# A change to a kernel

A Trainium2 kernel in Tile. Each change is traced through the code before it is run; then its result is given, and at the end why.

## The inputs

From the reference program:

~~~python
D_MODEL = 1024
BATCH = 1
SEQ = 1024
DEPTH = 1
N_META = 16
D_CONV = D_MODEL
CONV_WIDTH = 31
HG_HEADS = 8
HG_DK = 128
HG_DV = D_MODEL // HG_HEADS
D_HK = HG_HEADS * HG_DK
D_HV = HG_HEADS * HG_DV
CHUNK = 64
EPS = 1e-6
SPLIT_SIZES = (D_CONV, D_CONV, D_CONV, D_HK, D_HK, D_HV, D_HV, D_MODEL, D_MODEL)
D_IN = D_CONV * 3 + D_HK * 2 + D_HV * 2 + D_MODEL * 2
kernel_name = "hybrid_conformer_hgrn2_gated_block"
_first_inputs = setup_inputs
_narrow_inputs = setup_inputs
_drawn_inputs = setup_inputs
def setup_inputs(seed: int = 0) -> dict:
    key = jax.random.key(seed)
    ks = jax.random.split(key, 16)
    f32 = jnp.float32
    nrm = lambda k, shape, s: jax.random.normal(k, shape, f32) * s
    return {
        "x": nrm(ks[0], (BATCH, SEQ, D_MODEL), 1.0),
        "meta_tokens": nrm(ks[1], (N_META, D_MODEL), 1.0),
        "norm_g": 1.0 + nrm(ks[2], (DEPTH, D_MODEL), 0.02),
        "w_in": nrm(ks[3], (DEPTH, D_MODEL, D_IN), D_MODEL ** -0.5),
        "conv_w": nrm(ks[4], (DEPTH, CONV_WIDTH, D_CONV), CONV_WIDTH ** -0.5),
        "conv_b": nrm(ks[5], (DEPTH, D_CONV), 0.02),
        "ln_g": 1.0 + nrm(ks[6], (DEPTH, D_CONV), 0.02),
        "ln_b": nrm(ks[7], (DEPTH, D_CONV), 0.02),
        "w_conv_out": nrm(ks[8], (DEPTH, D_CONV, D_MODEL), D_CONV ** -0.5),
        "lb_logits": nrm(ks[9], (DEPTH + 1, D_HK), 0.5),
        "gnorm_g": 1.0 + nrm(ks[10], (DEPTH, D_HV), 0.02),
        "w_rec_out": nrm(ks[11], (DEPTH, D_HV, D_MODEL), D_HV ** -0.5),
        "w_out": nrm(ks[12], (DEPTH, D_MODEL, D_MODEL), D_MODEL ** -0.5),
        "final_g": 1.0 + nrm(ks[13], (D_MODEL,), 0.02),
    }
def setup_inputs(seed=0):
    import zlib
    import numpy as np
    out = dict(_first_inputs(seed))
    spreads = {}
    factors = {'norm_g': 5.198,
     'conv_b': 7.996,
     'ln_g': 8.0,
     'ln_b': 8.0,
     'lb_logits': 3.279,
     'gnorm_g': 8.0,
     'final_g': 2.742}
    for name, (base, spread) in spreads.items():
        noise = np.random.default_rng([zlib.crc32(name.encode()), seed]).standard_normal(out[name].shape)
        drawn = base * np.exp(spread * noise) if base else spread * noise
        out[name] = __import__('jax').numpy.asarray(drawn.astype(out[name].dtype))
    for name, factor in factors.items():
        out[name] = (out[name] * factor).astype(out[name].dtype)
    return out
def setup_inputs(seed=0):
    out = dict(_narrow_inputs(seed))
    wider = {'ln_g': 5.31, 'ln_b': 5.58, 'gnorm_g': 4.03, 'final_g': 3.09}
    for name, times in wider.items():
        mean = out[name].mean()
        out[name] = (mean + times * (out[name] - mean)).astype(out[name].dtype)
    return out
def setup_inputs(seed=0):
    import zlib
    import numpy as np
    out = dict(_drawn_inputs(seed))
    spreads = {}
    factors = {}
    for name, (base, spread) in spreads.items():
        noise = np.random.default_rng([zlib.crc32(name.encode()), seed]).standard_normal(out[name].shape)
        drawn = base * np.exp(spread * noise) if base else spread * noise
        out[name] = __import__('jax').numpy.asarray(drawn.astype(out[name].dtype))
    for name, factor in factors.items():
        out[name] = (out[name] * factor).astype(out[name].dtype)
    return out
~~~

## The kernel

This version passes the check below. Parts that the changes do not touch are left out, as marked.

~~~python
from contextlib import ExitStack
import concourse.bass as bass
import concourse.tile as tile
from concourse import mybir
from concourse.masks import make_identity
from concourse._compat import with_exitstack
F32 = mybir.dt.float32
F32R = mybir.dt.float32r
I32 = mybir.dt.int32
U8 = mybir.dt.uint8
AF = mybir.ActivationFunctionType
ALU = mybir.AluOpType
PSUM = bass.MemoryType.PSUM
P = 128
D = 1024
KT = 8
T = 1024
NM = 16
L = T + NM
LH = 528
LX = 2 * LH
NC = 8
EPS = 1e-6
TAPS = 31
MAGIC = 1597463007.0
FB = ((0, 264, 0), (264, 264, 264), (LH + NM, 256, LH), (LH + NM + 256, 256, LH + 256))
RB = ((NM, 512, 0), (LH + NM, 512, 512))
RB0 = ((0, 512, 0), (512, 512, 512))
# ... lines 29 to 37 stand in the diff
@with_exitstack
def hybrid_kernel(ctx: ExitStack, tc: tile.TileContext, xT, xtok, wv, wp, wro, wco, wout, prm, fg, msk, out):
    nc = tc.nc
    act, dve, pe = nc.scalar, nc.vector, nc.tensor
    const = ctx.enter_context(tc.tile_pool(name="const", bufs=1))
    big = ctx.enter_context(tc.tile_pool(name="big", bufs=SLOTS))
# ... lines 44 to 46 left out
    dram = ctx.enter_context(tc.tile_pool(name="dram", bufs=1, space=bass.MemoryType.DRAM))
    first = ExitStack()
    qx = first.enter_context(tc.tile_pool(name="qx", bufs=2))
    wpool = first.enter_context(tc.tile_pool(name="wpool", bufs=3))
    def tok(c):
        return NM + c * P + (NM if c >= 4 else 0)
    def slot(name, n=LX, dt=F32, parts=P):
        return big.tile([parts, n], dt, name=name, tag="s")
    def mm_bank():
        return pmm.tile([P, 512], F32, name="mm", tag="mm")
    def hg_bank():
# ... lines 58 to 74 left out
    dve.tensor_tensor(out=lbe, in0=lbl.rearrange("p (a k) -> p a k", a=2),
                      in1=lbm.unsqueeze(1).broadcast_to([P, 2, KT]), op=ALU.subtract)
    act.activation(out=lbe, in_=lbe, func=AF.Exp)
    lbs = const.tile([P, KT], F32, name="lbs")
    dve.tensor_tensor(out=lbs, in0=lbe[:, 0, :], in1=lbe[:, 1, :], op=ALU.add)
# ... lines 80 to 83 left out
    dve.tensor_scalar(out=oml, in0=lb, scalar1=-1.0, scalar2=1.0, op0=ALU.mult, op1=ALU.add)
    def rsqrt(out_ap, ms, n, tag):
        h = small.tile([P, n], F32, name=f"rh_{tag}", tag=f"rh{n}")
        dve.tensor_scalar(out=h, in0=ms, scalar1=0.5, scalar2=None, op0=ALU.mult)
        y = small.tile([P, n], F32, name=f"ry_{tag}", tag=f"ry{n}")
        dve.tensor_scalar(out=y.bitcast(I32), in0=ms.bitcast(I32), scalar1=-0.5, scalar2=MAGIC,
                          op0=ALU.mult, op1=ALU.add)
        t = small.tile([P, n], F32, name=f"rt_{tag}", tag=f"rt{n}")
        for it in range(3):
            dve.tensor_tensor(out=t, in0=y, in1=y, op=ALU.mult)
            dve.tensor_tensor(out=t, in0=t, in1=h, op=ALU.mult)
# ... lines 95 to 100 stand in the diff
        tc.add_manual_dep(ins.ins, mark.ins.name,
                          mybir.DependencyInfo(mybir.DependencyClass.NoSync, mybir.DependencyReason.DATA),
                          reason="prefetch distance")
    def in_order(ld):
        if first_loads:
            gated(ld, first_loads[0])
        first_loads[:] = [ld]
    def split(src, hi, lo):
        act.copy(out=hi, in_=src)
        dve.tensor_tensor(out=lo, in0=src, in1=hi.bitcast(F32), op=ALU.subtract)
    def split_dma(src, hi, lo):
        act.copy(out=hi, in_=src)
        act.activation(out=lo, in_=hi.bitcast(F32), func=AF.Copy, scale=-1.0)
        nc.gpsimd.dma_start(out=lo, in_=src, accum_op=ALU.add)
    def load_w(src, n=KT * P, chain=False, cuts=None, then=None):
        raw = wpool.tile([P, n], F32, name="wraw", tag="wraw", bufs=2)
        hi = wpool.tile([P, n], F32R, name="whi", tag="whi", bufs=3)
        lo = wpool.tile([P, n], F32R, name="wlo", tag="wlo", bufs=3)
        cuts = cuts or (0, n)
        for o0, o1 in zip(cuts, cuts[1:]):
            ld = nc.sync.dma_start(out=raw[:, o0:o1], in_=src[:, o0:o1])
# ... lines 122 to 125 left out
            (split if chain else split_dma)(raw[:, o0:o1], hi[:, o0:o1], lo[:, o0:o1])
# ... lines 127 to 129 left out
        return hi, lo
# ... lines 131 to 133 left out
    def load_x(k):
        x = slot(f"x{k}")
        hi = slot(f"xhi{k}", dt=F32R)
        lo = slot(f"xlo{k}", dt=F32R)
        xs.append(x)
        xhi.append(hi)
        xlo.append(lo)
        cuts = (0, NM + 2 * P, LX) if k == 0 else (0, LX)
        for p0, p1 in zip(cuts, cuts[1:]):
            in_order(nc.sync.dma_start(out=x[:, p0:p1], in_=xT[:, k, p0:p1]))
        for p0, p1 in zip(cuts, cuts[1:]):
            act.activation(out=hi[:, p0:p1], in_=x[:, p0:p1], func=AF.Copy, scale=norm_g[:, k:k + 1])
            dve.scalar_tensor_tensor(out=lo[:, p0:p1], in0=x[:, p0:p1], scalar=norm_g[:, k:k + 1],
                                     in1=hi[:, p0:p1].bitcast(F32), op0=ALU.mult, op1=ALU.subtract)
    w_v0.append(load_w(wv[0, 0], chain=True, cuts=(0, 256, KT * P), then=lambda: load_x(0)))
    for k in range(KT):
# ... lines 150 to 155 left out
        else:
            sq = slot("sq")
            act.activation(out=sq, in_=xs[k], func=AF.Square)
            dve.tensor_tensor(out=s2, in0=s2, in1=sq, op=ALU.add)
    vmm = []
    def v_mm(ps, k, c, ws, hi, lo, pair, first, last, shared):
        whi, wlo = (w[:, (k % 4) * 256:(k % 4 + 1) * 256] for w in ws[k // 4])
        kw = {"skip_group_check": True} if shared else {}
        if c < NC:
            p0 = tok(c)
            a, b = hi[k][:, p0:p0 + P], lo[k][:, p0:p0 + P]
            pe.matmul(ps, lhsT=a, rhs=whi, start=first, stop=False, **kw)
            pe.matmul(ps, lhsT=a, rhs=wlo, start=False, stop=False, **kw)
            mm = pe.matmul(ps, lhsT=b, rhs=whi, start=False, stop=last, **kw)
        else:
            pe.matmul(ps[0:2 * NM], lhsT=pair[k], rhs=whi, start=first, stop=False, **kw)
            mm = pe.matmul(ps[0:NM], lhsT=hi[k][:, 0:NM], rhs=wlo, start=False, stop=last, **kw)
        vmm[:] = [mm]
    vm = slot("vm", D, parts=2 * NM)
    def meta_pair(hi, lo, name):
        t = const.tile([P, 2, NM], F32R, name=name)
        nc.gpsimd.tensor_copy(out=t[:, 0, :], in_=hi[:, 0:NM].bitcast(F32))
        nc.gpsimd.tensor_copy(out=t[:, 1, :], in_=lo[:, 0:NM].bitcast(F32))
        return t.rearrange("p a n -> p (a n)")
    vt = [None] * NC
    w_v1 = [load_w(wv[1, a], chain=True) for a in range(2)]
    xpair = [meta_pair(xhi[k], xlo[k], f"xpair{k}") for k in range(KT)]
    v0_banks = [mm_bank() for _ in range(4)] + [hg_bank()]
# ... lines 184 to 189 left out
    pb = hg_bank()
    for c in range(NC):
# ... lines 192 to 195 left out
    dve.tensor_scalar(out=ms[:, 0:8], in0=pb[:, 0:8], scalar1=EPS, scalar2=None, op0=ALU.add)
    dve.tensor_scalar(out=ms[0:2 * NM, 8:9], in0=pb[0:2 * NM, 8:9], scalar1=EPS, scalar2=None, op0=ALU.add)
    rtok = const.tile([P, 9], F32, name="rtok")
    rsqrt(rtok, ms, 9, "x")
    def diag_tok(r):
        dg = slot("diag", T)
# ... lines 202 to 206 left out
    def bcast_tok(dg):
        res = []
        for b in range(2):
            ps = hg_bank()
# ... lines 211 to 213 left out
    unit = [0.0]
    def v_evac(q, c, ps, scaled):
        n = P if c < NC else 2 * NM
        for a in range(2):
            src = ps[0:n, a * P:(a + 1) * P]
            h = 2 * q + a
            dst = vt[h][:, c * P:(c + 1) * P] if c < NC else vm[:, h * P:(h + 1) * P]
            if scaled:
                act.activation(out=dst, in_=src, func=AF.Copy, scale=rtok[0:n, c:c + 1])
            else:
                act.copy(out=dst, in_=src)
    for a in range(2):
        vt[a] = slot(f"v{a}", T)
    for c in range(9):
        v_evac(0, c, v0_banks[c // 2][:, (c % 2) * 256:(c % 2 + 1) * 256], True)
    def v_quarter(q, ws, hi, lo, pair, scaled):
        for a in range(2):
            vt[2 * q + a] = slot(f"v{2 * q + a}", T)
        for c in range(9):
            ps = hg_bank() if scaled and c < 2 else mm_bank()
            for k in range(KT):
                v_mm(ps[:, 0:256], k, c, ws, hi, lo, pair, k == 0, k == KT - 1, False)
                unit[0] = 0.33 if c < NC else 0.22
                yield
            v_evac(q, c, ps, scaled)
    v1 = v_quarter(1, w_v1, xhi, xlo, xpair, True)
    for _ in range(16):
# ... lines 241 to 244 left out
    pb2 = hg_bank()
    gated(pe.matmul(pb2[:, 0:NM], lhsT=ones[0:NM, :], rhs=dgm, start=True, stop=True), vmm[0])
    act.copy(out=rbc[:, 0:NM], in_=pb2[:, 0:NM])
    for b, ps in enumerate(bcast_tok(diag_tok(rtok[:, 0:8]))):
        act.copy(out=rbc[:, b * LH + NM:(b + 1) * LH], in_=ps)
        if b == 0:
            act.copy(out=rbc[:, LH:LH + NM], in_=ps[:, 512 - NM:512])
    def wslice(w, k):
        if isinstance(w, tuple):
            return w[k // 4][:, (k % 4) * P:(k % 4 + 1) * P]
        return w[:, k * P:(k + 1) * P]
    def project(w, xh, xl, blocks):
        whi, wlo = w
        for i, (o, n, dst) in enumerate(blocks):
            ps = mm_bank()
            for k in range(KT):
                a, b = wslice(whi, k), wslice(wlo, k)
                mm = pe.matmul(ps[:, 0:n], lhsT=a, rhs=xh[k][:, o:o + n], start=(k == 0), stop=False)
# ... lines 263 to 269 stand in the diff
            yield dst, n, ps
    oT_d = dram.tile([KT, P, T], F32, name="oT_d")
    TT = dve.tensor_tensor
    def halves(t, m):
        return t.rearrange("p (b two m) -> p b two m", two=2, m=m)
    def score(K, Qv, s0, s1, w):
        ps = hg_bank()
        for c in range(NC):
# ... lines 278 to 281 left out
        return ps[:, 0:48 * NC].rearrange("p (c x) -> p c x", x=48)
    def put(dst, off, data):
        n = 1
        for d in dst.shape[1:]:
            n *= d
        m = mk[:, off:off + n]
        if len(dst.shape) == 4:
            m = m.rearrange("p (a b c) -> p a b c", b=dst.shape[2], c=dst.shape[3])
        elif len(dst.shape) == 3:
            m = m.rearrange("p (a b) -> p a b", b=dst.shape[2])
        dve.copy_predicated(out=dst, mask=m, data=data)
# ... lines 293 to 296 left out
        TT(out=SP[:, :, 1], in0=Pv[:, :, 2], in1=Pv[:, :, 3], op=ALU.mult)
        TT(out=SP[:, :, 0], in0=Pv[:, :, 1], in1=SP[:, :, 1], op=ALU.mult)
        TT(out=Pn, in0=Pv[:, :, 0], in1=SP[:, :, 0], op=ALU.mult)
    def hgrn(j, Fg, K, QD):
# ... lines 301 to 303 left out
        at = slot("attn", T).rearrange("p (c t) -> p c t", c=NC)
        nc.gpsimd.memset(at, 0.0)
        ad = small.tile([P, NC, 32], F32, name="attnd")
        nc.gpsimd.memset(ad, 0.0)
        F2 = Fr.rearrange("p (j e) -> p e j", e=2)
        TT(out=QD[:, 2, :], in0=QD[:, 1, :], in1=F2[:, 1, :], op=M)
        yield
# ... lines 311 to 319 left out
        TT(out=K2[:, 0, :], in0=K2[:, 0, :], in1=Fg.rearrange("p (j e) -> p e j", e=2)[:, 1, :], op=M)
        PA = slot("PA", L)
        P2 = PA[:, 0:520]
        TT(out=P2, in0=Fg.rearrange("p (j e) -> p e j", e=2)[:, 0, :],
           in1=Fg.rearrange("p (j e) -> p e j", e=2)[:, 1, :], op=M)
        P2v = PA[:, 8:520].rearrange("p (b i) -> p i b", i=4)
        TT(out=QX4[:, 2:7:4], in0=QX4[:, 4:6], in1=P2v[:, 1:3].unsqueeze(3).broadcast_to([P, 2, 128, 2]), op=M)
        TT(out=QX4[:, 3], in0=QX4[:, 6], in1=P2v[:, 1].unsqueeze(2).broadcast_to([P, 128, 2]), op=M)
# ... lines 328 to 330 left out
        yield
        p2 = score(Kr, QX, 1, 7, 8)
        QY = qx.tile([P, 7, 256], F32, name="QY", tag="qx")
        placed.add(j)
# ... lines 335 to 348 left out
        TT(out=K8, in0=K8, in1=SP.unsqueeze(3).broadcast_to([P, 130, 3, 2]), op=M)
        P8v = P8[:, 2:130].rearrange("p (b i) -> p i b", i=4)
        TT(out=QY4[:, 2:7:4], in0=QY4[:, 4:6], in1=P8v[:, 1:3].unsqueeze(3).broadcast_to([P, 2, 32, 8]), op=M)
        TT(out=QY4[:, 3], in0=QY4[:, 6], in1=P8v[:, 1].unsqueeze(2).broadcast_to([P, 32, 8]), op=M)
        pv = p2.rearrange("p c (s b e) -> p s c b e", s=6, e=2)
        adv = ad.rearrange("p c (b i e) -> p i c b e", i=4, e=2)
        for g0, g1, i0, off in ((0, 3, 1, 384), (3, 5, 2, 576), (5, 6, 3, 704)):
            n = g1 - g0
            dve.copy_predicated(out=adv[:, i0:i0 + n], data=pv[:, g0:g1],
                                mask=mk[:, off:off + 64 * n].rearrange("p (s c b e) -> p s c b e", s=n, c=NC, e=2))
        yield
        p3 = score(Kr, QY, 1, 7, 8)
        Q = slot("Q", T)
        Qt = Q.rearrange("p (b i u) -> p i b u", i=4, u=8)
        TT(out=Qt[:, 1:4], in0=QY4[:, 1:4],
           in1=P8v[:, 0].unsqueeze(1).unsqueeze(3).broadcast_to([P, 3, 32, 8]), op=M)
# ... lines 365 to 367 left out
        suffix(P8[:, 2:130].rearrange("p (b i) -> p b i", i=4), SP2, P32)
        K32 = Kr.rearrange("p (b j u) -> p b j u", j=4, u=8)[:, :, 0:3]
        TT(out=K32, in0=K32, in1=SP2.unsqueeze(3).broadcast_to([P, 32, 3, 8]), op=M)
        dve.tensor_scalar(out=K[:, 0:8], in0=K[:, 0:8], scalar1=P8[:, 1:2], scalar2=None, op0=M)
        for g0, g1, i0, off in ((0, 3, 1, 768), (3, 5, 2, 960), (5, 6, 3, 1088)):
            put(ad[:, :, 8 * i0:8 * (i0 + g1 - g0)], off, p3[:, :, 8 * g0:8 * g1])
        for i in range(4):
            act.copy(out=at[32 * i:32 * i + 32, :, 32 * i:32 * i + 32], in_=ad[32 * i:32 * i + 32])
        yield
        off = 128
        Pm = P32
        for m in (32, 64):
            ps = hg_bank()
            if m == 32:
                for c in range(NC):
                    for hf in range(2):
# ... lines 384 to 386 left out
                for hf in range(2):
                    act.copy(out=at[hf * 64:hf * 64 + 32, :, hf * 64 + 32:hf * 64 + 64],
                             in_=ps[hf * 64:hf * 64 + 32, 0:256].rearrange("p (c t) -> p c t", c=NC))
            else:
                for c in range(NC):
# ... lines 392 to 394 left out
                act.copy(out=at[0:64, :, 64:128], in_=ps[0:64, :].rearrange("p (c t) -> p c t", c=NC))
            n = T // m
# ... lines 397 to 404 left out
            yield
        KTt = slot("KT", T)
        km = small.tile([P, 2, NM], F32, name="km")
        nc.gpsimd.tensor_copy(out=km, in_=K[:, 0:NM].unsqueeze(1).broadcast_to([P, 2, NM]))
        pk = [hg_bank(), hg_bank()]
        for c in range(NC):
            dst = pk[c // 4][:, (c % 4) * P:(c % 4 + 1) * P]
            if c < 7:
                pe.transpose(dst, Kr[:, c * P:(c + 1) * P], ident)
            else:
                pe.transpose(dst[0:2 * NM, :], km.rearrange("p a n -> p (a n)"), ident)
# ... lines 416 to 418 left out
        yield
        S = slot("S", T)
        pd = [hg_bank(), hg_bank()]
        dS = []
        for c in range(NC):
            dst = pd[c // 4][:, (c % 4) * P:(c % 4 + 1) * P]
            dS.append(dst)
            if c == 0:
                pe.matmul(dst, lhsT=KTt[0:2 * NM, 896:1024], rhs=vm[:, j * P:(j + 1) * P], start=True, stop=True)
            else:
                pe.matmul(dst, lhsT=KTt[:, (c - 1) * P:c * P], rhs=vt[j][:, (c - 1) * P:c * P],
                          start=True, stop=True)
        act.copy(out=S[:, 0:P], in_=dS[0])
        for c in range(1, NC):
            dve.scalar_tensor_tensor(out=S[:, c * P:(c + 1) * P], in0=S[:, (c - 1) * P:c * P],
                                     scalar=Pm[:, c - 1:c], in1=dS[c], op0=ALU.mult, op1=ALU.add)
        yield
        o_n = slot("on", T)
        ss = small.tile([P, NC], F32, name="ss")
        po = []
        for b in range(2):
            ps = hg_bank()
            po.append(ps)
            for c in range(4 * b, 4 * b + 4):
                dst = ps[:, (c % 4) * P:(c % 4 + 1) * P]
                pe.matmul(dst, lhsT=at[:, c, :], rhs=vt[j][:, c * P:(c + 1) * P], start=True, stop=False)
                pe.matmul(dst, lhsT=Q[:, c * P:(c + 1) * P], rhs=S[:, c * P:(c + 1) * P], start=False, stop=True)
# ... lines 446 to 449 left out
            yield
        mso = small.tile([P, NC], F32, name="mso")
        dve.tensor_scalar(out=mso, in0=ss, scalar1=1.0 / P, scalar2=EPS, op0=ALU.mult, op1=ALU.add)
        ro = small.tile([P, NC], F32, name="ro")
        rsqrt(ro, mso, NC, "o")
# ... lines 455 to 458 left out
        yield
        oT = slot("oT", T)
        for b in range(2):
            ps = hg_bank()
# ... lines 463 to 467 left out
    hh, hl, hpair = [], [], []
    h_d = dram.tile([KT, P, LX], F32, name="h_d")
    jobs = []
    def normalise():
        hs = []
        for k in range(KT + 1):
            if k < KT:
# ... lines 475 to 478 left out
                nc.gpsimd.dma_start(out=h_d[k], in_=h)
                hh.append(slot(f"hh{k}", dt=F32R))
                hl.append(slot(f"hl{k}", dt=F32R))
                act.copy(out=hh[k], in_=h)
            if k > 0:
                TT(out=hl[k - 1], in0=hs[k - 1], in1=hh[k - 1].bitcast(F32), op=ALU.subtract)
            yield
    head = {}
    placed = set()
    def f_job(j):
        def run(w):
            Fg = slot("F", L)
            K = slot("K", L)
            for blk in project(w, hh, hl, FB):
                yield
                if blk is None:
# ... lines 495 to 498 left out
                dve.tensor_scalar(out=fs, in0=fs, scalar1=oml[:, j:j + 1], scalar2=lb[:, j:j + 1],
                                  op0=ALU.mult, op1=ALU.add)
                dve.tensor_scalar(out=K[:, o:o + n], in0=fs, scalar1=-1.0, scalar2=1.0,
                                  op0=ALU.mult, op1=ALU.add)
            head[j] = (Fg, K)
        return run
    def q_job(j):
        def run(w):
            while j > 0 and j - 1 not in placed:
                step(bg)
            QD = qx.tile([P, 3, 512], F32, name="QD", tag="qx")
            for blk in project(w, hh, hl, RB):
                yield
# ... lines 512 to 519 left out
            bg.append(hgrn(j, *head.pop(j), QD))
        return run
    def v_job(q):
        def run(ws):
            if not hpair:
                hpair.extend(meta_pair(hh[k], hl[k], f"hpair{k}") for k in range(KT))
# ... lines 526 to 531 stand in the diff
        cj = slot(f"c{j}", T)
        conv[j] = cj
        dve.tensor_scalar(out=cj, in0=a[:, NM:L], scalar1=cw[:, j, TAPS - 1:TAPS], scalar2=conv_b[:, j:j + 1],
                          op0=ALU.mult, op1=ALU.add)
        cbg.append(conv_taps(j, a, cj))
    def gb_job(j):
        def run(w):
            sg = slot("glu", L)
            for blk in project(w, hh, hl, FB):
                yield
                if blk is None:
                    continue
                o, n, ps = blk
                act.activation(out=sg[:, o:o + n], in_=ps[:, 0:n], func=AF.Sigmoid)
            glu[j] = sg
        return run
    def ga_job(j):
        def run(w):
            a = glu.pop(j)
            for blk in project(w, hh, hl, FB):
                yield
                if blk is None:
                    continue
                o, n, ps = blk
                TT(out=a[:, o:o + n], in0=a[:, o:o + n], in1=ps[:, 0:n], op=ALU.mult)
            conv_start(j, a)
        return run
    def conv_taps(j, a, cj):
        for d in range(1, TAPS):
            p0 = max(NM, d)
            dst = cj[:, p0 - NM:T]
            dve.scalar_tensor_tensor(out=dst, in0=a[:, p0 - d:L - d], scalar=cw[:, j, TAPS - 1 - d:TAPS - d],
                                     in1=dst, op0=ALU.mult, op1=ALU.add)
            yield
        if j == 0:
            cs = slot("csum", T)
            nc.gpsimd.tensor_copy(out=cs, in_=cj)
            csum.append(cs)
        else:
            TT(out=csum[0], in0=csum[0], in1=cj, op=ALU.add)
        if j < NSPILL:
            nc.gpsimd.dma_start(out=c_d[j], in_=cj)
# ... lines 574 to 579 stand in the diff
                next(q[0])
                return True
            except StopIteration:
                q.pop(0)
        return False
    def drain(q):
        while step(q):
            pass
    def tick():
        count[0] += unit[0]
# ... lines 590 to 596 stand in the diff
        count[2] += unit[0]
        if count[2] >= SUM_GAP:
            count[2] = 0.0
            step(sbg)
    SECT = {"glu": (1, 0), "rec": (5, 7), "z": (2, 6)}
    sums = {kind: dram.tile([4, KT, P, 512], F32, name=f"sum_{kind}") for kind in SECT}
    def blk(kind, r, h, j0, j1):
# ... lines 604 to 611 stand in the diff
            batches.append((
                ((s[0], a[1, 0]), (s[2], a[1, 0]), (s[1], a[0, 0]), (s[3], a[0, 1])),
                ((s[0], a[1, 1]), (s[2], a[0, 0])),
                ((s[1], s[0]),),
                ((s[3], s[1]),)))
        for t in range(len(batches) + 3):
            for st in range(4):
# ... lines 619 to 637 stand in the diff
        nc.gpsimd.tensor_copy(out=mk[:, i * 576:(i + 1) * 576], in_=mf)
    nrm = normalise()
    for i, _ in enumerate(v1):
        if i % 6 == 0:
            next(nrm, None)
    for _ in nrm:
        pass
    def execute(job):
        fn, w = job
        for _ in fn(w):
            tick()
    pending = None
    for srcs, fn in jobs:
        ws = [load_w(s) for s in srcs]
        if pending is not None:
# ... lines 653 to 700 stand in the diff
        return hh[k + 4][:, 0:LH], hl[k + 4][:, 0:LH]
    def b22(k):
        return hh[k + 4][:, LH:LX], hl[k + 4][:, LH:LX]
    def t7(k):
        return hh[k][:, LH:LX], hl[k][:, LH:LX]
    def tcomb(i):
        return lambda k: (tt[i][k][:, 0], tt[i][k][:, 1])
    parity = [0]
    def strassen(m0, cols, put):
        if len(cols) == 1:
            parity[0] ^= 1
            alloc = [(mm_bank, hg_bank)[parity[0]]]
        else:
            alloc = [mm_bank, hg_bank]
        C = range(len(cols))
        def product(i, ps, mov, start=True):
            whi, wlo = take(m0 + i)
            for c, (o, n) in enumerate(cols):
                for k in range(4):
                    a, b = whi[:, k * P:(k + 1) * P], wlo[:, k * P:(k + 1) * P]
                    xh, xl = (m[:, o:o + n] for m in mov(k))
                    mm = pe.matmul(ps[c], lhsT=a, rhs=xh, start=start and k == 0, stop=False, skip_group_check=True)
                    if i == 0 and c == 0 and k == 0:
                        marks.append(mm)
                    pe.matmul(ps[c], lhsT=a, rhs=xl, start=False, stop=False, skip_group_check=True)
                    pe.matmul(ps[c], lhsT=b, rhs=xh, start=False, stop=k == 3, skip_group_check=True)
                    unit[0] = 3 * n / 2400.0
                    yield
        def banks():
            return [alloc[c]()[:, 0:n] for c, (o, n) in enumerate(cols)]
# ... lines 731 to 733 left out
        yield from product(0, X, b11)
# ... lines 735 to 738 left out
        yield from product(1, W, tcomb(6))
        for c in C:
            TT(out=v[c], in0=v[c], in1=W[c], op=ALU.subtract)
        yield from product(2, X, b21, False)
# ... lines 743 to 745 left out
        yield from product(3, Y, t7)
        w = tmp()
        for c in C:
            TT(out=w[c], in0=v[c], in1=Y[c], op=ALU.add)
        Z = banks()
        yield from product(4, Z, tcomb(5))
        for c in C:
            TT(out=w[c], in0=w[c], in1=Z[c], op=ALU.add)
            put(3, c, w[c])
        yield from product(5, Y, tcomb(4), False)
        u = tmp()
        for c in C:
            TT(out=u[c], in0=v[c], in1=Y[c], op=ALU.add)
            put(2, c, u[c])
        yield from product(6, Z, b22, False)
# ... lines 761 to 768 stand in the diff
    grec_d = dram.tile([KT, P, T], F32, name="grec_d")
    def glu_unit(j):
        def run(m0):
            a = slot("glu", L)
            neg = {}
            def put(q, c, src):
                if q < 2:
                    if q == 0:
                        dst = a[:, c * 264:(c + 1) * 264]
                    else:
                        dst = a[:, LH:LH + 248] if c == 0 else a[:, LH + 248:L]
                        src = src[:, NM:264] if c == 0 else src
                    act.activation(out=dst, in_=src, func=AF.Sigmoid)
                    if q == 1:
                        low = neg[c][:, NM:264] if c == 0 else neg[c]
                        dve.scalar_tensor_tensor(out=dst, in0=low, scalar=-1.0, in1=dst, op0=ALU.mult, op1=ALU.mult)
                elif q == 2:
                    dst = a[:, c * 264:(c + 1) * 264]
                    dve.scalar_tensor_tensor(out=dst, in0=src, scalar=-1.0, in1=dst, op0=ALU.mult, op1=ALU.mult)
                else:
                    neg[c] = src
            yield from strassen(m0, ((0, 264), (264, 264)), put)
            conv_start(j, a)
        return run
    def gate_unit(dst1, dst2, j, with_o):
        def run(m0):
            if with_o:
                oT = slot("oT2", T)
                gated(nc.sync.dma_start(out=oT, in_=oT_d[j]), marks[-1])
            def put(q, c, src):
                b = slice((q % 2) * 512, (q % 2 + 1) * 512)
                if q < 2:
                    dst = work("g1") if q == 0 else src
# ... lines 802 to 808 stand in the diff
                    act.activation(out=src, in_=src, func=AF.Sigmoid, scale=-1.0)
                    nc.scalar.dma_start(out=dst2[j][:, b], in_=src)
            yield from strassen(m0, ((NM, 512),), put)
        return run
    def add_pair(kind, j, fn):
        units.append((len(pieces), fn))
# ... lines 815 to 820 stand in the diff
            pieces.extend([src[:, 0:512], src[:, 512:1024]])
    def take_tile(m):
        a, b = take(m), take(m + 1)
        return (a[0], b[0]), (a[1], b[1])
# ... lines 825 to 834 stand in the diff
        for j in range(NSPILL):
            cj = slot(f"cr{j}", T)
            gated(nc.gpsimd.dma_start(out=cj, in_=c_d[j]), marks[-1])
            conv[j] = cj
    def ro_evac(j, o, n, ps, sm):
        TT(out=sm[o // 512], in0=sm[o // 512], in1=ps, op=ALU.mult)
        nc.gpsimd.dma_start(out=grec_d[j][:, o:o + n], in_=sm[o // 512])
    def load_halves(src, name):
        res = []
        for b in range(2):
            t = work(name)
# ... lines 846 to 871 stand in the diff
            w = take_tile(m0)
            sm = load_halves(gmr_d[j], "gr")
            for blk in project(w, rh, rl, RB0):
                yield
                if blk is not None:
                    o, n, ps = blk
                    ro_evac(j, o, n, ps, sm)
# ... lines 879 to 881 left out
    def ln_stats():
        s = csum.pop()
        pm = []
        for b in range(2):
            ps = hg_bank()
            pe.matmul(ps, lhsT=inv, rhs=s[:, b * 512:(b + 1) * 512], start=True, stop=True)
            pm.append(ps)
        vs = slot("vs", T)
        for j in range(KT):
            for b in range(2):
                cb = conv[j][:, b * 512:(b + 1) * 512]
                TT(out=cb, in0=cb, in1=pm[b], op=ALU.subtract)
            if j == 0:
                act.activation(out=vs, in_=conv[j], func=AF.Square)
            else:
                sq = slot("lsq", T)
                act.activation(out=sq, in_=conv[j], func=AF.Square)
                TT(out=vs, in0=vs, in1=sq, op=ALU.add)
        lnr.append(vs)
    def ln_var():
        vs = lnr.pop()
        pv = hg_bank()
        for c in range(NC):
            pe.matmul(pv[:, c:c + 1], lhsT=vs[:, c * P:(c + 1) * P], rhs=inv[:, 0:1], start=True, stop=True)
        mv = const.tile([P, NC], F32, name="mv")
        dve.tensor_scalar(out=mv, in0=pv[:, 0:NC], scalar1=EPS, scalar2=None, op0=ALU.add)
        rv = const.tile([P, NC], F32, name="rv")
        rsqrt(rv, mv, NC, "ln")
# ... lines 910 to 912 left out
    def ln_apply():
        pr = lnr
        for j in range(KT):
            for b in range(2):
                cb = conv[j][:, b * 512:(b + 1) * 512]
# ... lines 918 to 924 stand in the diff
            ch.append(hi)
            cl.append(lo)
    mh, ml = [], []
    def co_unit(j):
        def run(m0):
            w = take_tile(m0)
            sm = load_halves(gmc_d[j], "gc")
            gr = load_halves(grec_d[j], "gd")
            hi = slot(f"mh{j}", T, F32R)
            lo = slot(f"ml{j}", T, F32R)
            for blk in project(w, ch, cl, RB0):
                yield
# ... lines 937 to 939 left out
                b, bs = o // 512, slice(o, o + n)
                TT(out=sm[b], in0=sm[b], in1=ps, op=ALU.mult)
                TT(out=gr[b], in0=gr[b], in1=sm[b], op=ALU.add)
                split(gr[b], hi[:, bs], lo[:, bs])
            mh.append(hi)
            ml.append(lo)
        return run
    def simple(fn):
        def run(m0):
            fn()
# ... lines 950 to 972 stand in the diff
        if j == LN_AT + 3:
            add_plain([], simple(ln_var))
        if j == LN_AT + 4:
            add_plain([], simple(ln_bcast))
# ... lines 977 to 984 stand in the diff
    fgt = slot("fgt", T)
    gated(nc.sync.dma_start(out=fgt, in_=fg), marks[-2])
    wo = []
    for k in range(KT):
        if k < 3:
            his, los = [[half(n, n, 7, F32R) for _ in range(2)] for n in ("wh", "wl")]
# ... lines 991 to 997 stand in the diff
    def out_mm(ps, c, bs, k):
        a, l = mh[k][:, c * P:(c + 1) * P], ml[k][:, c * P:(c + 1) * P]
        b, o = bs.start // 512, bs.start % 512
        whi, wlo = (w[b][:, o:o + bs.stop - bs.start] for w in wo[k])
        pe.matmul(ps, lhsT=a, rhs=whi, start=(k == 0), stop=False)
        pe.matmul(ps, lhsT=a, rhs=wlo, start=False, stop=False)
        pe.matmul(ps, lhsT=l, rhs=whi, start=False, stop=(k == KT - 1))
    xt, yj, fs = {}, {}, {}
    halves2 = (slice(0, 512), slice(512, 1024))
    def residual(ps, c, b, bs):
        TT(out=xt[c][:, bs], in0=xt[c][:, bs], in1=ps, op=ALU.add)
        act.activation(out=yj[c][:, bs], in_=xt[c][:, bs], func=AF.Square, accum_out=fs[c][:, b:b + 1])
        if c == NC - 1:
            TT(out=xt[c][:, bs], in0=xt[c][:, bs], in1=fgt[:, bs], op=ALU.mult)
    def finish(c):
        fm = small.tile([P, 1], F32, name="fm")
        TT(out=fm, in0=fs[c][:, 0:1], in1=fs[c][:, 1:2], op=ALU.add)
        if c == NC - 1:
            TT(out=fm, in0=fm, in1=fs[c][:, 2:3], op=ALU.add)
        dve.tensor_scalar(out=fm, in0=fm, scalar1=1.0 / D, scalar2=EPS, op0=ALU.mult, op1=ALU.add)
        fr = small.tile([P, 1], F32, name="fr")
        rsqrt(fr, fm, 1, "f")
        for b in range(2):
            bs = slice(b * 512, (b + 1) * 512)
            if c < NC - 1:
                dve.scalar_tensor_tensor(out=yj[c][:, bs], in0=xt[c][:, bs], scalar=fr, in1=fgt[:, bs],
                                         op0=ALU.mult, op1=ALU.mult)
            else:
                dve.tensor_scalar(out=yj[c][:, bs], in0=xt[c][:, bs], scalar1=fr, scalar2=None, op0=ALU.mult)
            nc.sync.dma_start(out=out[c * P:(c + 1) * P, bs], in_=yj[c][:, bs])
    for c in range(NC):
        xt[c] = slot("xt", D)
        gated(nc.gpsimd.dma_start(out=xt[c], in_=xtok[c * P:(c + 1) * P, :]), marks[-1])
# ... lines 1031 to 1034 left out
        if c == 1:
            ps = {(e, b): mm_bank() for e in range(2) for b in range(2)}
# ... lines 1037 to 1045 left out
        pieces = halves2 if c < NC - 1 else (slice(0, 512), slice(512, 768), slice(768, 1024))
        for b, bs in enumerate(pieces):
            ps = hg_bank() if c % 4 < 2 or b == 0 else mm_bank()
            ps = ps[:, 0:bs.stop - bs.start]
            for k in range(KT):
                out_mm(ps, c, bs, k)
            residual(ps, c, b, bs)
        finish(c)
def block_masks():
    import numpy as np
    s = (np.arange(P) % 32).reshape(P, 1, 1, 1, 1)
    c = np.zeros((1, 1, NC, 1, 1), int)
# ... lines 1058 to 1062 left out
    for js in ((0, 0, 0), (1, 2), (1,)):
        q = np.array(js).reshape(1, len(js), 1, 1, 1)
        parts.append((s // 2 == 4 * b + q + c + z))
    for js in ((0, 0, 0), (1, 2), (1,)):
        q = np.array(js).reshape(1, 1, len(js), 1)
        parts.append(s[..., 0] // 8 == q + np.zeros((1, NC, 1, 8), int))
    return np.concatenate([p.reshape(P, -1) for p in parts], axis=1).astype(np.float32)
def kernel(x, meta_tokens, norm_g, w_in, conv_w, conv_b, ln_g, ln_b, w_conv_out,
# ... lines 1071 to 1081 left out
    def col(v):
        return A(v).reshape(KT, P).T
# ... lines 1084 to 1086 left out
    arrays = {
        "xT": np.concatenate([full[:LH], full[LH - NM:]], axis=0).T.reshape(KT, P, LX).transpose(1, 0, 2),
        "xtok": x0,
        "wv": wi.reshape(2, 4, P, 4, 256).transpose(3, 0, 2, 1, 4).reshape(4, 2, P, 1024),
        "wp": others,
        "wro": tiles(A(w_rec_out)[0]),
        "wco": tiles(A(w_conv_out)[0]),
        "wout": A(w_out)[0].reshape(KT, P, D),
        "prm": np.concatenate(
            [col(v[0]) for v in (norm_g, conv_b, ln_g, ln_b, gnorm_g)]
            + [col(A(lb_logits)[0]), col(A(lb_logits)[1]),
               cw.T.reshape(KT, P, TAPS).transpose(1, 0, 2).reshape(P, KT * TAPS)], axis=1),
# ... lines 1099 to 1103 left out
    for name, a in arrays.items():
        a = np.ascontiguousarray(a)
        feed[f"in_{name}_dram"] = a
        aps.append(nc.dram_tensor(f"in_{name}_dram", a.shape, mybir.dt.from_np(a.dtype), kind="ExternalInput").ap())
# ... lines 1108 to 1112 left out
~~~

## The check

Each version is built for the chip and then run in the instruction-level simulator with its race detector on. The run must end, and the outputs must be finite and agree with the reference within bounds. A version can fail by a data race, a semaphore race, a deadlock, NaN or inf, wrong values, a read of memory that it has not written, or a refusal by the build. The simulator fills memory that was never written with NaN and refuses most reads of bytes that still belong to an earlier tile. Tile gives a tile its slot at its first write; tiles of one tag take their slots in the order in which the code first writes them, while other ready work may be reordered; a deadlock over slots is found when the kernel is built.

## Change 1, to the kernel above

~~~diff
--- before.py
+++ after.py
@@ -29,9 +29,10 @@
 SLOTS = 35
 NSPILL = 6
 HG_GAP = 1.85
-CONV_RATE = 0.57
-SUM_GAP = 3.6
-GLU_OVER = 15
+CONV_RATE = 0.6
+SUM_GAP = 2.6
+GLU_OVER = 14
+EARLY_RATE = 0.36
 LN_AT = 3
 LOADS_AHEAD = 7
 SPLITS_AHEAD = 5
@@ -95,6 +96,7 @@
             dve.scalar_tensor_tensor(out=out_ap if it == 2 else y, in0=t, scalar=1.5, in1=y,
                                      op0=ALU.subtract, op1=ALU.mult, reverse0=(it == 2))
     marks = []
+    last = []
     early = []
     first_loads = []
     def gated(ins, mark):
@@ -263,7 +265,7 @@
                 if i == 0 and k == 0:
                     marks.append(mm)
                 pe.matmul(ps[:, 0:n], lhsT=a, rhs=xl[k][:, o:o + n], start=False, stop=False)
-                pe.matmul(ps[:, 0:n], lhsT=b, rhs=xh[k][:, o:o + n], start=False, stop=(k == KT - 1))
+                last[:] = [pe.matmul(ps[:, 0:n], lhsT=b, rhs=xh[k][:, o:o + n], start=False, stop=(k == KT - 1))]
                 unit[0] = 3 * n / 2400.0
                 if k < KT - 1:
                     yield None
@@ -526,6 +528,7 @@
             yield from v_quarter(q, ws, hh, hl, hpair, False)
         return run
     conv = [None] * KT
+    c_d = dram.tile([KT, P, T], F32, name="c_d")
     csum = []
     glu = {}
     def conv_start(j, a):
@@ -574,6 +577,7 @@
         yield
     bg, cbg = [], []
     count = [0.0, 0.0, 0.0]
+    rate = [EARLY_RATE]
     def step(q):
         while q:
             try:
@@ -590,7 +594,7 @@
         if count[0] >= HG_GAP:
             count[0] = 0.0
             step(bg)
-        count[1] += CONV_RATE * unit[0]
+        count[1] += rate[0] * unit[0]
         while count[1] >= 1.0:
             count[1] -= 1.0
             step(cbg)
@@ -604,8 +608,8 @@
         return wp[SECT[kind][r], j0:j1, :, h * 512:(h + 1) * 512].rearrange("j p n -> p j n")
     def weight_sums():
         batches = []
-        for kind, j0, j1 in (("rec", 0, 2), ("glu", 1, 3), ("rec", 2, 4), ("glu", 3, 5), ("rec", 4, 6),
-                             ("glu", 5, 8), ("rec", 6, 8), ("z", 0, 2), ("z", 2, 4),
+        for kind, j0, j1 in (("rec", 0, 2), ("glu", 3, 5), ("rec", 2, 4), ("rec", 4, 6), ("glu", 5, 8),
+                             ("rec", 6, 8), ("z", 0, 2), ("z", 2, 4),
                              ("z", 4, 6), ("z", 6, 8)):
             s = [sums[kind][i, j0:j1].rearrange("j p n -> p j n") for i in range(4)]
             a = {(r, h): blk(kind, r, h, j0, j1) for r in range(2) for h in range(2)}
@@ -619,19 +623,52 @@
                 if 0 <= t - st < len(batches):
                     for dst, src in batches[t - st][st]:
                         if st == 0:
-                            nc.sync.dma_start(out=dst, in_=src)
+                            gated(nc.sync.dma_start(out=dst, in_=src), last[0])
                         else:
-                            nc.gpsimd.dma_start(out=dst, in_=src, accum_op=ALU.add)
+                            gated(nc.gpsimd.dma_start(out=dst, in_=src, accum_op=ALU.add), last[0])
                         yield
     sbg = [weight_sums()]
+    tt = {4: [], 5: [], 6: []}
+    def h_sums():
+        for k in range(4):
+            ha, hb = slot("ha"), slot("hb")
+            gated(nc.sync.dma_start(out=ha, in_=h_d[k]), last[0])
+            gated(nc.sync.dma_start(out=hb, in_=h_d[k + 4]), last[0])
+            b1, b2 = ha[:, 0:LH], ha[:, LH:LX]
+            b3, b4 = hb[:, 0:LH], hb[:, LH:LX]
+            TT(out=b1, in0=b1, in1=b2, op=ALU.subtract)
+            TT(out=b4, in0=b1, in1=b4, op=ALU.add)
+            TT(out=b3, in0=b4, in1=b3, op=ALU.subtract)
+            for i, src in ((6, b4), (5, b1), (4, b3)):
+                t = slot(f"t{i}_{k}", dt=F32R).rearrange("p (a n) -> p a n", a=2)
+                split_dma(src, t[:, 0], t[:, 1])
+                tt[i].append(t)
+            yield
+    def drained():
+        drain(bg)
+        yield
+    def h_last():
+        for k in range(4):
+            t = slot("t7")
+            nc.sync.dma_start(out=t[:, 0:LH], in_=h_d[k][:, LH:LX])
+            nc.sync.dma_start(out=t[:, LH:LX], in_=h_d[k + 4][:, LH:LX])
+            TT(out=t[:, 0:LH], in0=t[:, LH:LX], in1=t[:, 0:LH], op=ALU.subtract)
+            split_dma(t[:, 0:LH], hh[k][:, LH:LX], hl[k][:, LH:LX])
     for j in range(NC):
         jobs.append(([wp[4, j]], f_job(j)))
         jobs.append(([wp[3, j]], q_job(j)))
         if j in (1, 3):
             q = j // 2 + 2
             jobs.append(([wv[q, 0], wv[q, 1]], v_job(q)))
-    jobs.append(([wp[1, 0]], gb_job(0)))
-    jobs.append(([wp[0, 0]], ga_job(0)))
+        if j == 4:
+            jobs.append(([wp[1, 0]], gb_job(0)))
+            jobs.append(([wp[0, 0]], ga_job(0)))
+    for j in (1, 2):
+        jobs.append(([wp[1, j]], gb_job(j)))
+        jobs.append(([wp[0, j]], ga_job(j)))
+        if j == 1:
+            jobs.append(([], lambda w: drained()))
+            jobs.append(([], lambda w: h_sums()))
     for i in range(2):
         mf = slot("mf", 576)
         nc.gpsimd.dma_start(out=mf, in_=msk[:, i * 576:(i + 1) * 576])
@@ -653,48 +690,31 @@
             execute(pending)
         pending = (fn, ws[0] if len(ws) == 1 else ws)
     execute(pending)
-    drain(bg)
     drain(sbg)
     first.close()
+    rate[0] = CONV_RATE
     hp = ctx.enter_context(tc.tile_pool(name="hp", bufs=6, reuse_waits="tile"))
     def half(name, tag, bufs, dt=F32):
         return hp.tile([P, 512], dt, name=name, tag=tag, bufs=bufs)
     def work(name="e"):
-        return half(name, "e", 6)
+        return half(name, "e", 7)
     units, pieces = [], []
     raws, splits = [], []
+    on_dve = set()
     def take(m):
         while len(raws) < min(m + LOADS_AHEAD, len(pieces)):
-            raw = half("wr", "wr", 6)
+            raw = half("wr", "wr", 5)
             nc.sync.dma_start(out=raw, in_=pieces[len(raws)])
             raws.append(raw)
         while len(splits) < min(m + SPLITS_AHEAD, len(pieces)):
             hi = half("wh", "wh", 7, F32R)
             lo = half("wl", "wl", 7, F32R)
-            split_dma(raws[len(splits)], hi, lo)
+            (split if len(splits) in on_dve else split_dma)(raws[len(splits)], hi, lo)
             raws[len(splits)] = None
             splits.append((hi, lo))
         w = splits[m]
         splits[m] = None
         return w
-    tt = {4: [], 5: [], 6: []}
-    def h_sums():
-        for k in range(4):
-            ha, hb = slot("ha"), slot("hb")
-            nc.sync.dma_start(out=ha, in_=h_d[k])
-            nc.sync.dma_start(out=hb, in_=h_d[k + 4])
-            t56 = slot("t56").rearrange("p (a n) -> p a n", a=2)
-            t74 = slot("t74").rearrange("p (a n) -> p a n", a=2)
-            b11, b12, b21, b22 = ha[:, 0:LH], ha[:, LH:LX], hb[:, 0:LH], hb[:, LH:LX]
-            TT(out=t56[:, 0], in0=b11, in1=b12, op=ALU.subtract)
-            TT(out=t56[:, 1], in0=t56[:, 0], in1=b22, op=ALU.add)
-            TT(out=t74[:, 0], in0=b22, in1=b12, op=ALU.subtract)
-            TT(out=t74[:, 1], in0=t56[:, 1], in1=b21, op=ALU.subtract)
-            for i, src in ((6, t56[:, 1]), (5, t56[:, 0]), (4, t74[:, 1])):
-                t = slot(f"t{i}_{k}", dt=F32R).rearrange("p (a n) -> p a n", a=2)
-                split_dma(src, t[:, 0], t[:, 1])
-                tt[i].append(t)
-            split_dma(t74[:, 0], hh[k][:, LH:LX], hl[k][:, LH:LX])
     def b11(k):
         return hh[k][:, 0:LH], hl[k][:, 0:LH]
     def b21(k):
@@ -761,8 +781,8 @@
         for c in C:
             TT(out=v[c], in0=v[c], in1=Z[c], op=ALU.add)
             put(1, c, v[c])
-    c_d = dram.tile([KT, P, T], F32, name="c_d")
-    rec_d = dram.tile([KT, P, T], F32, name="rec_d")
+    rh_d = dram.tile([KT, P, T], F32, name="rh_d")
+    rl_d = dram.tile([KT, P, T], F32, name="rl_d")
     gmr_d = dram.tile([KT, P, T], F32, name="gmr_d")
     sz_d = dram.tile([KT, P, T], F32, name="sz_d")
     gmc_d = dram.tile([KT, P, T], F32, name="gmc_d")
@@ -802,7 +822,10 @@
                     act.activation(out=dst, in_=src, func=AF.Silu)
                     if with_o:
                         TT(out=dst, in0=dst, in1=oT[:, b], op=ALU.mult)
-                        nc.sync.dma_start(out=dst1[j][:, b], in_=dst)
+                        hi, lo = half("eh", "e", 7, F32R), half("el", "e", 7, F32R)
+                        split(dst, hi, lo)
+                        nc.scalar.dma_start(out=rh_d[j][:, b], in_=hi.bitcast(F32))
+                        nc.sync.dma_start(out=rl_d[j][:, b], in_=lo.bitcast(F32))
                     else:
                         nc.scalar.dma_start(out=dst1[j][:, b], in_=dst)
                 else:
@@ -815,6 +838,7 @@
         a = {(r, h): wp[SECT[kind][r], j][:, h * 512:(h + 1) * 512] for r in range(2) for h in range(2)}
         s = [sums[kind][i, j] for i in range(4)]
         pieces.extend([a[0, 0], s[1], a[0, 1], s[2], s[0], a[1, 1], s[3]])
+        on_dve.update(len(pieces) - i for i in ((2, 6) if kind == "rec" else (4,)))
     def add_plain(srcs, fn):
         units.append((len(pieces), fn))
         for src in srcs:
@@ -825,10 +849,9 @@
     rh, rl = [], []
     def rec_reload():
         for k in range(KT):
-            r = slot(f"r{k}", T)
-            nc.sync.dma_start(out=r, in_=rec_d[k])
             hi, lo = slot(f"rh{k}", T, F32R), slot(f"rl{k}", T, F32R)
-            split_dma(r, hi, lo)
+            nc.gpsimd.dma_start(out=hi, in_=rh_d[k])
+            nc.gpsimd.dma_start(out=lo, in_=rl_d[k])
             rh.append(hi)
             rl.append(lo)
     def c_reload():
@@ -846,26 +869,26 @@
             gated(nc.sync.dma_start(out=t, in_=src[:, b * 512:(b + 1) * 512]), marks[-1])
             res.append(t)
         return res
-    def ro_first(j0):
+    def ro_first(js):
         def run(m0):
-            ws = [take_tile(m0), take_tile(m0 + 2)]
-            sm = [load_halves(gmr_d[j0], "gr"), load_halves(gmr_d[j0 + 1], "gr")]
-            ps = [[mm_bank() for b in range(2)] for e in range(2)]
+            ws = [take_tile(m0 + 2 * i) for i in range(len(js))]
+            sm = [load_halves(gmr_d[j], "gr") for j in js]
+            ps = [[(mm_bank if i < 2 else hg_bank)() for b in range(2)] for i in range(len(js))]
             for k in range(KT):
-                for e in range(2):
-                    a, l = (wslice(w, k) for w in ws[e])
+                for i in range(len(js)):
+                    a, l = (wslice(w, k) for w in ws[i])
                     for b in range(2):
                         bs = slice(b * 512, (b + 1) * 512)
-                        mm = pe.matmul(ps[e][b], lhsT=a, rhs=rh[k][:, bs], start=k == 0, stop=False)
-                        if k == 0 and e == 0 and b == 0:
+                        mm = pe.matmul(ps[i][b], lhsT=a, rhs=rh[k][:, bs], start=k == 0, stop=False)
+                        if k == 0 and i == 0 and b == 0:
                             marks.append(mm)
-                        pe.matmul(ps[e][b], lhsT=a, rhs=rl[k][:, bs], start=False, stop=False)
-                        pe.matmul(ps[e][b], lhsT=l, rhs=rh[k][:, bs], start=False, stop=k == KT - 1)
+                        pe.matmul(ps[i][b], lhsT=l, rhs=rh[k][:, bs], start=False, stop=False)
+                        pe.matmul(ps[i][b], lhsT=a, rhs=rl[k][:, bs], start=False, stop=k == KT - 1)
                         unit[0] = 0.64
                         yield
-            for e in range(2):
+            for i, j in enumerate(js):
                 for b in range(2):
-                    ro_evac(j0 + e, b * 512, 512, ps[e][b], sm[e])
+                    ro_evac(j, b * 512, 512, ps[i][b], sm[i])
         return run
     def ro_unit(j):
         def run(m0):
@@ -918,7 +941,7 @@
                 TT(out=cb, in0=cb, in1=pr[b], op=ALU.mult)
             act.activation(out=conv[j], in_=conv[j], func=AF.Silu, scale=ln_g[:, j:j + 1], bias=ln_b[:, j:j + 1])
             sz = slot("sz", T)
-            gated(nc.gpsimd.dma_start(out=sz, in_=sz_d[j]), marks[-2])
+            nc.gpsimd.dma_start(out=sz, in_=sz_d[j])
             TT(out=sz, in0=sz, in1=conv[j], op=ALU.mult)
             hi, lo = slot(f"ch{j}", T, F32R), slot(f"cl{j}", T, F32R)
             split(sz, hi, lo)
@@ -950,23 +973,23 @@
             yield
         return run
     order = []
-    nglu = 1
+    nglu = 3
     for i in range(16):
         order.append(("rec", i) if i < 8 else ("z", i - 8))
-        if (i + 1) * 7 // GLU_OVER >= nglu and nglu < KT:
+        if (i + 1) * 5 // GLU_OVER >= nglu - 2 and nglu < KT:
             order.append(("glu", nglu))
             nglu += 1
     for kind, j in order:
         if kind == "glu":
             add_pair(kind, j, glu_unit(j))
         elif kind == "rec":
-            add_pair(kind, j, gate_unit(rec_d, gmr_d, j, True))
+            add_pair(kind, j, gate_unit(None, gmr_d, j, True))
         else:
             add_pair(kind, j, gate_unit(sz_d, gmc_d, j, False))
     add_plain([], simple(rec_reload))
-    add_plain([wro[0], wro[1]], ro_first(0))
+    add_plain([wro[0], wro[1], wro[2]], ro_first((0, 1, 2)))
     add_plain([], simple(c_reload))
-    for j in range(2, KT):
+    for j in range(3, KT):
         if j == LN_AT:
             add_plain([], simple(lambda: drain(cbg)))
             add_plain([], simple(ln_stats))
@@ -977,8 +1000,9 @@
             add_plain([], simple(ln_apply))
         add_plain([wro[j]], ro_unit(j))
     for j in range(KT):
+        on_dve.update((len(pieces), len(pieces) + 1))
         add_plain([wco[j]], co_unit(j))
-    h_sums()
+    h_last()
     for m0, fn in units:
         for _ in fn(m0):
             tick()
@@ -991,7 +1015,7 @@
         else:
             his, los = [[t[:, 0:512], t[:, 512:1024]] for t in (slot(f"woh{k}", D, F32R), slot(f"wol{k}", D, F32R))]
         for b in range(2):
-            raw = half("wr", "wr", 6)
+            raw = half("wr", "wr", 5)
             gated(nc.sync.dma_start(out=raw, in_=wout[k][:, b * 512:(b + 1) * 512]), marks[-3])
             split(raw, his[b], los[b])
         wo.append((his, los))
~~~

### Trace

1. Hunks in order.
- Constants: conv rates 0.36 then 0.6, `SUM_GAP` 2.6, `GLU_OVER` 14.
- `last` holds the latest matmul of `project`; `c_d` is created earlier; `tick` uses `rate[0]`.
- `weight_sums`: glu sums for j 3..7 only; its DMAs are gated on `last[0]`.
- `h_sums` (tag "s") moves into the job list, in place; new `drained`, `h_last`; glu 0, 1, 2 run as plain jobs.
- Pool `hp`: "e" 6→7, "wr" 6→5; `on_dve` picks `split`.
- `rec_d` becomes `rh_d`, `rl_d`; `gate_unit` splits into "e" tiles; `rec_reload` loads hi and lo.
- `ro_first` takes three tiles, 4 mm banks and 2 hg banks.
- `sz` load ungated; unit order from glu 3; ro loop from 3; `h_last()` before the units.

2. Is `last[0]` defined at first use? Only `execute` calls `tick`, and the first job is `f_job(0)`, whose `project` sets `last[:]` before its first yield. Every gate points to a matmul traced earlier, so it adds no backward edge. `c_d` now exists before `conv_taps(0)` spills. Empty `srcs` give `ws = []`, which the lambdas ignore.

3. Algebra of the sums. Old: t5 = b11−b12, t6 = t5+b22, t4 = t6−b21, t7 = b22−b12. New: `b1 = b1 − b2` is t5, `b4 = b1 + b4` is t6, `b3 = b4 − b3` is t4, and the tuple `((6, b4), (5, b1), (4, b3))` matches. In `h_last`, `t[:, 0:LH]` holds b12 and `t[:, LH:LX]` holds b22; `in0 − in1` is b22−b12. It overwrites `hh[k][:, LH:LX]`, which `gb_job(2)` and `ga_job(2)` read, but it is traced after `execute(pending)`, so those jobs see the original h. The values agree.

4. Is `bg` empty before `first.close()`? Job order ends q7, gb1, ga1, drained, h_sums, gb2, ga2. Only `q_job` appends to `bg`, and q7 runs before `drained`. The removed `drain(bg)` loses nothing.

5. Do the "s" slots (35) suffice at `h_sums`? An f, gb or ga job gives 8×(0.33+0.33+0.32+0.32) = 10.4 units, a q job 10.24. From the end of ga0 to the end of ga1: 3×20.64+20.8 = 82.7 units ×0.36 ≈ 30 steps; conv 0 needs 30 taps and one closing step. Live at k = 3: hh/hl 16, nine earlier tt, three new tt, `ha`, `hb`, glu0, c0, glu1, c1 = 34. If the closing step falls inside, `csum` takes a slot after the last tap has released glu0, still 34. `vt` and `vm` have their last readers in the drained heads. One slot is spare.

6. Slots elsewhere. At gb0/ga0: hh/hl 16, `vm`, at most vt3..7, glu0, c0 = 24, leaving 11 for the head tiles (F, K, attn, PA, Q, KT, S, on, oT and the next F, K), which are not all live together; some `hgrn` lines are left out. At `h_last`: 28, csum, glu1, c1, glu2, c2, `t7` = 34; each `t7` is released by its own `split_dma`.

7. Unit order. `(i+1)*5//14 >= nglu-2`: i = 2 gives 1, glu3; i = 5 gives 2, glu4; i = 8 gives 3, glu5; i = 11 gives 4, glu6; i = 13 gives 5, glu7. All five appear, and the batches (3,5), (5,8) write exactly `sums["glu"][:, 3:8]`; `drain(sbg)` traces them first. A gate unit gives 28×0.64×0.6 = 10.75 steps, a glu unit 56×0.33×0.6 = 11.1. Phase one ends near step 38. During rec0: 28, csum, glu1, c1, glu2, c2, `oT2` = 34. After rec2, step 70: conv 1 is done (62). After glu3: 28, csum, glu2, c2, glu3, c3, `oT2` = 34. After glu7: 28, csum, glu6 at most, c6, glu7, c7 = 33. The limit holds throughout.

8. Does `c_reload` read an unwritten `c_d[5]`? Conv 5 starts after glu5; z1..z3 give 32 steps and glu6 eleven more, so its spill is traced long before. `j == LN_AT` (3) is still inside `range(3, KT)`, so `drain(cbg)` and `ln_stats` remain.

9. `rh_d`, `rl_d`. `put(0)` writes b = 0:512 and `put(1)` writes 512:1024 for rec 0..7, before `rec_reload`. `dst1 = None` is not indexed in the `with_o` branch. The stores go from `hi.bitcast(F32)` to F32 DRAM: no cast, on ACT and SP queues. The reload has a float32r destination; the Trainium skill, DMA: Bandwidth & Descriptors, states that such a destination is a cast and needs the GpSimd queue, and both lines use `nc.gpsimd.dma_start`. Values already rounded to float32r come back unchanged. Tag "e" in a rec unit: v, g1, eh, el, w, u, then eh, el again; g1 and the first pair are released by their split and stores, which need no further "e" slot, so 7 is enough.

10. `ro_first((0, 1, 2))`: a slot deadlock? `take(m0+5)` traces splits up to m0+9, ten wh/wl tiles against 7 bufs, and raws up to m0+11. First writes keep code order, so m0..m0+6 get slots; the matmuls need only m0..m0+5. Splits m0+7..m0+9 wait for m0, m0+2, m0+4, released after k = 3. Raws m0+7..m0+11 are five tiles, equal to the new `bufs` of "wr", so each of these loads can get a slot. The matmuls depend on `rh`, `rl`, whose GpSimd loads are traced before those blocked accumulates. `sm` takes 6 of 7 "e" slots. PSUM: four `mm_bank` tiles are live together in `v0_banks`, two `hg_bank` tiles in `pk`; the pool lines are left out. Each bank has one group, `start=k == 0` on its first matmul and `stop` on its last. No cycle forms.

11. `on_dve`. Indices len−2 and len−6 (pieces 5 and 1), len−4 (piece 3), and both co pieces; the set is filled before the units run. A `split` of piece m+4 needs the slot of m−3, whose matmuls are traced earlier. `split` and `split_dma` both give src − hi.

12. Space and the ungated load. `hp` held 6+6+7+7 = 26 tiles of 2 KiB and now holds 7+5+7+7 = 26; every call of a tag passes the same `bufs`. The `sz` load cannot take a slot early, since "s" tiles are first written in code order, and `sz_d[j]` is written by the z units. The final `wr` loads are each released by their own `split`.

13. Weighing. No fault is certain. The possible one is a slot deadlock at build: "s" peaks at 34 of 35, with some allocations left out, and `ro_first` asks ten splits of seven slots. The riskiest new access is the write into `hh[k][:, LH:LX]`, closed by `h_last()` standing after `execute(pending)`; the `h_sums` peak is closed by the `drained` job before it. The version is expected to pass.

Verdict before the run: it passes the check (chance of passing: 77 in 100).

### Result

The version passed the check. It also gave the right result on a Trainium2 chip.

## Why change 1 passed

A near version deadlocked:

~~~text
DeadlockException: Deadlock detected!
Tile Q_5434 (needed by I-5436, InstTensorCopy from kernel.py::367) is waiting for a slot of tag 's' of pool 'big' (bufs=35); all of that tag's slots are held by K_4660, PA_5302, attn_5230, c0_3949, glu_5242, hh0_582, hh1_606, hh2_634, hh3_662, hh4_690, hh5_715, hh6_743, hh7_771, hl0_583, hl1_607, hl2_635, hl3_663, hl4_691, hl5_716, hl6_744, hl7_772, t4_0_5134, t4_1_5173, t4_2_5192, t4_3_5212, t5_0_5130, t5_1_5169, t5_2_5188, t5_3_5208, t6_0_5126, t6_1_5165, t6_2_5184, t6_3_5204, v7_2727, vm_191.
If the tiles on a line above must be live at the same time, raise bufs= for their tag or give some of them another tag.
[cut]
~~~

From that version to this one (the hunks that bear on the fault; 8 others are left out):

~~~diff
--- before.py
+++ after.py
@@ -646,4 +645,7 @@
                 tt[i].append(t)
             yield
+    def drained():
+        drain(bg)
+        yield
     def h_last():
         for k in range(4):
@@ -662,7 +664,10 @@
             jobs.append(([wp[1, 0]], gb_job(0)))
             jobs.append(([wp[0, 0]], ga_job(0)))
-    jobs.append(([], lambda w: h_sums()))
-    jobs.append(([wp[1, 1]], gb_job(1)))
-    jobs.append(([wp[0, 1]], ga_job(1)))
+    for j in (1, 2):
+        jobs.append(([wp[1, j]], gb_job(j)))
+        jobs.append(([wp[0, j]], ga_job(j)))
+        if j == 1:
+            jobs.append(([], lambda w: drained()))
+            jobs.append(([], lambda w: h_sums()))
     for i in range(2):
         mf = slot("mf", 576)
~~~

The tightest place is tag "s" (`SLOTS = 35`) once `h_sums` moves into the job list. Its twelve `t4/t5/t6` tiles and the sixteen `hh`/`hl` tiles stay live until the `strassen` units, leaving 7 slots. The deciding rule comes from the check and the message: tiles of one tag are first written in code order, so a tile with no free slot blocks every later one.

In the near version `h_sums()` was queued directly after the last `q_job`, with that head still in `bg`. The message lists 16 + 12, then `K_4660`, `PA_5302`, `attn_5230`, `v7_2727`, `vm_191`, `c0_3949` and `glu_5242`, which makes 35. `Q_5434` was the 36th. The five head tiles likely wait on that head's later steps. `c0` likely waits on `csum`, which is not among the holders. The rec unit of that head needs its `oT_d`, so the 28 cannot all free first.

Here `jobs.append(([], lambda w: drained()))` runs `drain(bg)` before `h_sums`. Every reader of the head tiles, `vt` and `vm` is therefore traced before the first `ha`. The peak in `h_sums` is 16 + 12 + `ha`, `hb` + two glu and two conv tiles = 34 (counted, not run). Before the change, the `drain(bg)` after `execute(pending)` gave the same protection.

The trace in hindsight. Step 5 decided it, with step 4: the count of 34 of 35 holds because `drained` precedes `h_sums`, which step 13 named. Two false statements. The first is step 2, "Only `execute` calls `tick`"; the loop `for m0, fn in units` calls it too, later, so `last[0]` is still set first. The second is step 13, which calls the write into `hh[k][:, LH:LX]` a new access; the old `h_sums()`, also called after `execute(pending)`, already made that write, and only its source tile is new. The counts in steps 5 to 8 and 10 to 12 recount correctly. Left-out lines carried step 9 (the `v`, `w`, `u` tiles of tag "e") and step 10 (PSUM pool sizes). Step 9's unchanged float32r reload was a guess. The pass settles the slot doubts for "s", "e" and `ro_first`; the chip run shows the reload is accurate enough.

To carry over. When long-lived tiles of a shared tag are allocated earlier, count that tag's live tiles at the new point, including those of background generators still in progress, and find the drain that finishes them first.
